# Transformer layers: windowed, axial and latent attention with norms and gates

A Trainium2 kernel in Tile, and a series of changes to it. Each change is traced through the code, then its result is given.

The kernel runs transformer layers over 1024 tokens and 256 context tokens, with activations kept feature-major in chunks of 128 partitions. Float32 operands are split into high and low float32r parts, and `mm3` adds three TensorE products per pair in PSUM. In the later attention, `attn_run` passes units through scores, maxima, exponentials, transposed probabilities and values, while `fill` advances generators that prepare or finish other work. `spine` chains the large matmul groups with NoSync edges, and a VectorE memset with Sync edges separates the two row groups that write `u.sr`. Tiles rotate through tagged slots in SBUF and PSUM, and waits derived from tile accesses order the engines and the DMA queues.

## The inputs

The reference program's inputs, by name, type and shape:

~~~text
x: float32 [1, 1024, 1024]
positions: int32 [1, 1024]
attn_norm: float32 [1, 1024]
w_in: float32 [1, 1024, 4352]
b_gate: float32 [1, 2048]
w_pool: float32 [1, 4, 256, 256]
pool_scale: float32 [1, 1024]
q_norm: float32 [1, 64]
k_norm: float32 [1, 64]
sinks: float32 [1, 16]
w_out: float32 [1, 1024, 1024]
ffn_norm: float32 [1, 1024]
w_up: float32 [1, 1024, 5632]
conv_w: float32 [1, 3, 5632]
conv_b: float32 [1, 5632]
w_down: float32 [1, 2816, 1024]
c_2: float32 [1, 1024]
ctx_2: float32 [1, 256, 1024]
c_ctx_2: float32 [1024]
l0_w_mod_2: float32 [1024, 3072]
l0_b_mod_2: float32 [3072]
l0_norm_2: float32 [1024]
l0_w_in_2: float32 [1024, 2560]
l0_q_norm_2: float32 [64]
l0_k_norm_2: float32 [64]
l0_w_out_2: float32 [1024, 1024]
l1_w_mod_2: float32 [1024, 3072]
l1_b_mod_2: float32 [3072]
l1_norm_2: float32 [1024]
l1_w_in_2: float32 [1024, 1696]
l1_kv_a_norm_2: float32 [256]
l1_w_kv_b_2: float32 [256, 2048]
l1_q_a_norm_2: float32 [384]
l1_w_q_b_2: float32 [384, 1536]
l1_q_norm_2: float32 [96]
l1_k_nope_norm_2: float32 [64]
l1_k_rope_norm_2: float32 [32]
l1_w_out_2: float32 [1024, 1024]
~~~

## The kernel

This version passes the check below. Parts that the changes do not touch are left out, as marked.

~~~python
from contextlib import ExitStack, nullcontext
import concourse.bass as bass
import concourse.tile as tile
from concourse import mybir
from concourse.masks import make_identity
F32 = mybir.dt.float32
F32R = mybir.dt.float32r
BF16 = mybir.dt.bfloat16
I32 = mybir.dt.int32
AF = mybir.ActivationFunctionType
ALU = mybir.AluOpType
AX = mybir.AxisListType
PSUM = bass.MemoryType.PSUM
DRAM = bass.MemoryType.DRAM
P = 128
D = 1024
S = 1024
L = 256
KD = D // P
EPS = 1e-6
NEG = -1.0e30
FF = 2816
NFF = FF // P
FF_CHUNKS = (4, 4, 4, 4, 3, 3)
WINDOWS = (2, 4, 8, 16)
CFG = [dict(order="s a0 a1 f v e0 e1 er f b0 b1 f c f", how="AADDA", p=5, pt=9, eng="PP"),
       dict(order="s a0 a1 f v e0 e1 er f b0 b1 f c f", how="AADDA", p=4, pt=9, eng="PPPP"),
       dict(step=512, spare=(1, 4, 7), stats=5, ctx=2, out=3, wlo=(3, 2, 4, 3, 3, 3, 0, 4), pri={}, pin=3, hold=(), fill=((2,) * 8, (2,) * 8), gates=((1, 1, 1, 1, 0, 1, 3, 1), (1,) * 8), eng0="DAPD", wv3=(1024, 2, 4), wv2=(512, 4, 6), w0=(512, 3, 4), wv1=(512, 2, 4), w4=(512, 3, 4), w2=(512, 2, 4), sq=("qt", "y1", "q"))]
RSQRT_MAGIC = float(0x5F1FFFF9)
SMALL1 = [
    ("n1", 8), ("b1q", 64), ("b1k", 64), ("sink", 16), ("bgate", 16), ("pscale", 8),
    ("n2", 8), ("cw", 132), ("cb", 44), ("l0n", 8), ("l0b", 24), ("l1n", 8), ("l1b", 24),
]
SMALL2 = [
    ("l0q", 64), ("l0qp", 64), ("l0k", 64), ("l0kp", 64),
]
# ... lines 37 to 40 left out
    def __init__(self):
        self.pts = {}
class Kernel:
    def __init__(self, ctx, tc, I, out, dbg=None):
        self.ctx, self.tc, self.nc, self.I, self.out = ctx, tc, tc.nc, I, out
        self.dbg = dbg or {}
        self.n = 0
        self.nsq = 2
# ... lines 49 to 52 left out
    def pri(self, key):
        n = CFG[2]["pri"].get(key)
        return self.tc.high_priority(n) if n else nullcontext()
    def t(self, pool, tag, shape, dt, bufs):
        self.n += 1
        return pool.tile(list(shape), dt, tag=tag, name=f"{tag}_{self.n}", bufs=bufs)
    def w2(self, tag, bufs, n=512, dt=F32):
        return self.t(self.B, tag, (P, n), dt, bufs)
    def sm(self, n, dt=F32):
        return self.t(self.SM, f"sm{n}", (P, n), dt, 24 if n <= 8 else 8)
    def ps(self, tag, dt=F32, shape=(P, 512)):
        return self.t(self.G, tag, shape, dt, self.gbufs[tag])
    def dram(self, name, shape, dt=F32):
        return self.DR.tile(list(shape), dt, tag=name, name=name, bufs=1)
# ... lines 67 to 69 left out
    def store(self, dst, src, key):
        queue = self.nc.gpsimd if key in CFG[2]["sq"] else self.nc.sync
        queue.dma_start(dst, src)
# ... lines 73 to 75 left out
    def split(self, hi, lo, src):
        self.nc.scalar.copy(hi, src)
        self.nc.vector.tensor_tensor(lo, src, hi.bitcast(F32), op=ALU.subtract)
# ... lines 79 to 109 left out
    def mm3(self, ps, pairs):
        nc = self.nc
        n = len(pairs)
        for i, ((lh, ll), (rh, rl)) in enumerate(pairs):
            nc.tensor.matmul(ps, lhsT=lh, rhs=rh, start=i == 0, stop=False)
            nc.tensor.matmul(ps, lhsT=lh, rhs=rl, start=False, stop=False)
            nc.tensor.matmul(ps, lhsT=ll, rhs=rh, start=False, stop=i == n - 1)
    def proj_fm(self, w, x, evac, order, K=KD, tag="GF", wtag="w"):
        for m, cs in order:
            wk = self.load_wk(w(m), K, P, wtag)
# ... lines 120 to 124 left out
    def rsqrt(self, src, n, mult, post=1.0):
        with self.pri("r"):
            return self.rsqrt_(src, n, mult, post)
    def rsqrt_(self, src, n, mult, post=1.0):
# ... lines 129 to 148 left out
        return stt(h, 5.0, y, ALU.add, ALU.mult)
    def norm_stats(self, xs, n, tag="GN"):
        with self.pri("n"):
            return self.norm_stats_(xs, n, tag)
    def norm_stats_(self, xs, n, tag="GN"):
        nc = self.nc
        nt = n // P
        acc = self.w2("nacc", 1)[:, :n]
        for k in range(KD):
# ... lines 158 to 160 left out
                sq = self.w2("nsq", self.nsq)[:, :n]
                nc.scalar.activation(sq, xs(k), AF.Square)
                nc.vector.tensor_tensor(acc, acc, sq, op=ALU.add)
        pm = self.ps(tag)
        for t in range(nt):
            nc.tensor.matmul(pm[:, t:t + 1], lhsT=acc[:, t * P:(t + 1) * P], rhs=self.ones[:, 0:1],
                             start=True, stop=True)
        r = self.rsqrt(pm[:, :nt], nt, 1.0 / D)
        dg = self.w2("nsq", self.nsq)[:, :n]
        nc.vector.tensor_tensor(dg.rearrange("p (t j) -> p t j", t=nt),
                                self.ident.unsqueeze(1).to_broadcast([P, nt, P]),
                                r.unsqueeze(2).to_broadcast([P, nt, P]), op=ALU.mult)
        pb = self.ps(tag)
        nc.tensor.matmul(pb[:, :n], lhsT=self.ones, rhs=dg, start=True, stop=True)
        rb = self.w2("nacc", 1)[:, :n]
        nc.scalar.copy(rb, pb[:, :n])
        return rb
    def norm_apply(self, rb, xs, n, outs, scale, shift=None, step=512, spare=()):
        with self.pri("a"):
            return self.norm_apply_(rb, xs, n, outs, scale, shift, step, spare)
    def norm_apply_(self, rb, xs, n, outs, scale, shift=None, step=512, spare=()):
        nc = self.nc
        tag, bufs = self.nh
        for c in range(0, n, step):
            cs = slice(c, min(n, c + step))
            for k in range(KD):
                hi, lo = (a[:, cs] for a in outs(k))
                h = self.w2(tag, bufs)[:, :cs.stop - c]
                nc.vector.scalar_tensor_tensor(h, xs(k)[:, cs], scale(k), rb[:, cs], ALU.mult, ALU.mult)
                if shift is None:
                    nc.scalar.copy(hi, h)
                    eng = nc.gpsimd if k in spare else nc.vector
                    eng.tensor_tensor(lo, h, hi.bitcast(F32), op=ALU.subtract)
                else:
                    nc.scalar.activation(hi, h, AF.Identity, bias=shift(k))
# ... lines 196 to 198 left out
    def load_small(self, pool, key, parts):
        n = sum(w for _, w in parts)
        tile_ = pool.tile([P, n], F32, name=key, bufs=1)
# ... lines 202 to 206 left out
    def setup(self):
        nc, tc, ctx = self.nc, self.tc, self.ctx
        self.C = ctx.enter_context(tc.tile_pool(name="C", bufs=1))
        self.SM = ctx.enter_context(tc.tile_pool(name="SM", bufs=24))
        self.DR = ctx.enter_context(tc.tile_pool(name="DR", bufs=1, space=DRAM))
        c = lambda shape, dt, name: self.C.tile(list(shape), dt, name=name)
# ... lines 213 to 227 left out
    def transpose_blocks(self, src, dst, tag, evac="act"):
        nc = self.nc
        for g0 in range(0, len(src), 4):
            g = min(4, len(src) - g0)
            pt = self.ps(tag, F32R)
            for i in range(g):
                nc.tensor.transpose(pt[:, i * P:(i + 1) * P], src[g0 + i], self.identr)
            s = pt[:, :g * P].bitcast(F32)
            d = dst[g0 // 4]
            if len(d.shape) == 3:
                s = s.rearrange("p (g j) -> p g j", g=g)
            if evac == "act":
                nc.scalar.copy(d, s)
            else:
                nc.vector.tensor_copy(d, s)
    def rope_tables_b1(self):
        nc, I = self.nc, self.I
        pool = self.KV
        c = lambda shape, dt, name: pool.tile(list(shape), dt, name=name, bufs=1)
# ... lines 247 to 309 left out
    def block1(self):
        nc, tc, I = self.nc, self.tc, self.I
        es = ExitStack()
        op = lambda name, side=None: es.enter_context(
            tc.tile_pool(name=name, bufs=1, side=side, reuse_waits="tile"))
# ... lines 315 to 321 left out
        self.G = es.enter_context(tc.tile_pool(name="G1", bufs=1, space=PSUM, reuse_waits="tile"))
        self.mask = self.KV.tile([P, 2, 256], F32, name="mask")
        self.load(self.mask, I["c_mask"])
        self.invcount = self.KV.tile([P, 4, 16], F32, name="invcount")
        self.load(self.invcount, I["c_inv"])
        self.y_d = self.dram("y_d", [KD, P, S])
        K = [[self.t(self.KV, f"K{kv}{p}", (P, S), F32R, 1) for p in range(2)] for kv in range(2)]
        V = [self.t(self.KV, f"V{kv}", (P, 8, 64), F32, 1) for kv in range(2)]
# ... lines 330 to 334 left out
        def x_first(k):
            x = self.t(self.T, "u", (P, 528), F32, 4)[:, :512] if k % 2 else self.t(self.T, "aa", (P, 512), F32, 4)
            self.load(x, I["xT"][k, :, 0:512])
            return x
        def make_h(rb, xs):
            H = [(self.t(self.H, "h", (P, 512), F32R, 16), self.t(self.H, "h", (P, 512), F32R, 16))
                 for _ in range(KD)]
            self.norm_apply(rb, xs, 512, lambda k: H[k], lambda k: self.so["n1"][:, k:k + 1], step=CFG[2]["step"],
                            spare=CFG[2]["spare"])
            return H
        self.nh = ("qa", 2)
        X = [x_first(k) for k in range(KD)]
        H = make_h(self.norm_stats(lambda k: X[k], 512, "GX"), lambda k: X[k])
        self.rope_tables_b1()
        for c in range(2):
            cs = slice(c * 512, c * 512 + 512)
            xtm = lambda k, t, H=H, c=c: tuple(a[:, (t - 4 * c) * P:(t - 4 * c + 1) * P] for a in H[k])
            xfm = lambda k, _, H=H: H[k]
            self.yy = {}
            self.keys_b1(c, xtm, K, V)
            fills = []
            gates = iter(())
            pend = []
            units = [(ch, u) for ch in range(4) for u in range(2)]
            stage, w, bts = {}, {}, {}
            def ahead(i):
                if i < len(units):
                    ch, u = units[i]
                    if u == 0:
                        w[ch] = self.load_wk(I["w_q"][ch], KD, 256, "v")
                    stage[i] = self.queries_b1(xtm, w[ch], 4 * c + 2 * u)
            ahead(0)
            ahead(1)
            for i, (ch, u) in enumerate(units):
                q1 = stage.pop(i)()
                if u == 0:
                    bt = self.t(self.T, "bt", (P, 2, 512), F32, 2)
                    fills.append(self.pool_branch(c, ch, xfm, carry, gates))
                for j in range(2):
                    t = 2 * u + j
                    back = self.window_front(ch, 4 * c + t, q1[:, 4 * j:4 * j + 4], K[ch // 2], V[ch // 2])
                    while pend:
                        pend.pop()()
                    self.advance(fills, CFG[2]["fill"][c][i])
                    pend.append(lambda back=back, bt=bt, t=t: back(bt, t))
                ahead(i + 2)
                if u == 1:
                    gates = self.attn_gate(c, ch, xfm, bt)
                if c == 0 and i == CFG[2]["stats"]:
                    rb = self.norm_stats(lambda k: x_load(k, 1), 512, "GX")
            self.advance(fills, 99)
            with tc.issue_after(self.score.ins) if c in CFG[2]["hold"] else nullcontext():
                next(gates), next(gates)
            if c == 0:
                X = {}
                def xs(k):
                    if k not in X:
                        X[k] = x_load(k, 1, ("x", "nsq")[k % 2])
                    return X[k]
                H = make_h(rb, xs)
# ... lines 395 to 398 left out
        es.close()
    def advance(self, gens, n):
        while gens and n:
            try:
                next(gens[0])
                n -= 1
            except StopIteration:
                gens.pop(0)
    def out_b1(self):
        nc, tc = self.nc, self.tc
        es = ExitStack()
        Yp = es.enter_context(tc.tile_pool(name="Y", bufs=1, reuse_waits="tile"))
        Y = {}
# ... lines 412 to 463 left out
    def ffn(self):
        nc, tc, I = self.nc, self.tc, self.I
        es = ExitStack()
        op = lambda name, side=None: es.enter_context(
            tc.tile_pool(name=name, bufs=1, side=side, reuse_waits="tile"))
        T = op("T2", "right")
# ... lines 470 to 531 left out
        return es, lambda c: down(*pend, (c,))
    def keys_b1(self, c, xtm, K, V):
        nc = self.nc
        w = self.load_wk(self.I["w_kv"], KD, 256, "v")
        for t0 in (4 * c, 4 * c + 2):
            ps_t = self.ps("GQ")
            self.pair_tm(ps_t, xtm, w, t0, 256)
            pv = ps_t.rearrange("p (t c) -> p t c", t=2)
            kc = self.w2("qb", 2)[:, :256]
            nc.scalar.copy(kc.rearrange("p (t c) -> p t c", t=2), pv[:, :, 0:128])
            kn = self.head_norm(kc, 4, 64, 1.0)
            kg = self.partial_rope_b1(kn, self.so["b1k"], t0, 2)
            src = kg.rearrange("p (h j) -> p h j", h=4).unsqueeze(2).to_broadcast([P, 4, 2, 64])
            hl = self.t(self.T, "qs", (P, 2, 4, 2, 64), F32R, 2)
            self.split(hl[:, 0], hl[:, 1], src)
            for kv in range(2):
                for part in range(2):
                    self.transpose_blocks(
                        [hl[:, part, t * 2 + kv].rearrange("p a j -> p (a j)") for t in range(2)],
                        [K[kv][part][:, t0 * P:(t0 + 2) * P]], "GX")
                vs = pv[:, :, 128 + kv * 64:192 + kv * 64]
                nc.scalar.copy(V[kv][:, t0:t0 + 2], vs)
    def queries_b1(self, xtm, w, t0):
        ps_t = self.ps("GQ")
        self.pair_tm(ps_t, xtm, w, t0, 256)
# ... lines 557 to 559 left out
        self.split(hl[:, :, 0, :], hl[:, :, 1, :], qg.rearrange("p (h j) -> p h j", h=8))
        def rest():
            q1 = self.t(self.T, "q1", (P, 8, P), F32R, 2)
            self.transpose_blocks([hl[:, i].rearrange("p a j -> p (a j)") for i in range(8)],
# ... lines 564 to 604 left out
        def gate(j):
            def ev_g(m, _, ps):
                tp = self.w2("tp", 4)
                nc.scalar.activation(tp, ps, AF.Tanh, bias=self.bg2[:, m:m + 1], scale=0.5)
                tps.append(tp)
            self.proj_fm(lambda m: I["w_g"][m], xfm, ev_g, [(2 * g + j, (0,))])
# ... lines 611 to 653 left out
    def window_front_(self, ch, n, q1, K, V):
# ... lines 655 to 684 left out
        for h in range(4):
            nc.gpsimd.tensor_scalar(p[:, h, :w], p[:, h, :w], rs[:, h:h + 1], 1.0, ALU.mult, ALU.mult)
        def back(bt, blk):
            po = self.ps("GO")
            order = (0, 2, 1, 3)
            for kt in kts:
                tp = self.ps("GX")
                for j, h in enumerate(order):
                    nc.tensor.transpose(tp[:, j * P:(j + 1) * P], p[:, h, kt * P:(kt + 1) * P], self.ident)
                pt = self.t(self.T, "pt", (P, 512), F32, 3)
                nc.scalar.copy(pt, tp)
                for a in range(2):
                    nc.tensor.matmul(po[64 * a:64 * a + 64, 0:256], lhsT=V[:, k0 + kt],
                                     rhs=pt[:, 256 * a:256 * a + 256], start=kt == 0, stop=kt == kts[-1])
            nc.vector.tensor_copy(bt[:, :, blk * P:(blk + 1) * P], po[:, 0:256].rearrange("p (m j) -> p m j", m=2))
        return back
    def edge(self, a, b, kind=mybir.DependencyClass.NoSync):
        self.tc.add_manual_dep(a, b.name, mybir.DependencyInfo(kind, mybir.DependencyReason.DATA), reason="order")
    def spine(self, group):
        bb, edge = self.nc.cur_bb.bb.instructions, self.edge
        ids = {id(i.ins) for i in group}
        first, pe = group[0].ins, group[0].ins.engine
        before = []
        for i in reversed(bb):
            if i is self.spine_last:
                break
            if i.engine == pe and id(i) not in ids:
                before.append(i)
        for i in before:
            if self.spine_last is not None:
                edge(i, self.spine_last)
            edge(first, i)
        if not before and self.spine_last is not None:
            edge(first, self.spine_last)
        for a, b in zip(group, group[1:]):
            edge(b.ins, a.ins)
        self.spine_last = group[-1].ins
    def scores(self, u):
        with self.pri("s"):
            return self.scores_(u)
    def scores_(self, u):
        nc = self.nc
        u.sr = self.ps("SR", shape=(P, 2, 256))
        u.s2 = [self.ps("S2", shape=(P, 1024)) for _ in range(2)]
        u.p = [None, None]
        for j, (q, k) in enumerate(u.rope):
            for c in range(2):
                nc.tensor.matmul(u.s2[j][:, c * 512:(c + 1) * 512], lhsT=q, rhs=k[:, c * 512:(c + 1) * 512],
                                 start=True, stop=False)
            mm = nc.tensor.matmul(u.sr[:, j], lhsT=q, rhs=k[:, S:S + L], start=j == 0, stop=False)
            if j == 0:
                first = mm.ins
            else:
                self.edge(mm.ins, first)
        group = []
        parts = ((0, 0), (0, 1), (1, 0))
        for pieces in zip((4, 0, 1, 2, 3), (0, 1, 2, 4, 3)):
            for i, (a, b) in enumerate(parts):
                for j, c in enumerate(pieces):
                    rows = slice(64 * j, 64 * j + 64)
                    o = u.sr[:, j] if c == 4 else u.s2[j][:, c * 256:(c + 1) * 256]
                    group.append(nc.tensor.matmul(o, lhsT=u.q[a][rows], rhs=u.k(b, c)[rows],
                                                  start=i == 0 and not u.rope,
                                                  stop=i == 2 and (not u.rope or c in (1, 3) or (c, j) == (4, 1))))
                    if c == 4 and j == 1 and i == 0:
                        self.edge(group[-1].ins, rest.ins, mybir.DependencyClass.Sync)
            if pieces[0] == 4:
                rest = nc.vector.memset(self.sm(1), 0.0)
                self.edge(rest.ins, group[-2].ins, mybir.DependencyClass.Sync)
        return group
    def maxima(self, u):
        with self.pri("s"):
            return self.maxima_(u)
    def maxima_(self, u):
        nc = self.nc
        nmb = self.sm(2)
        nc.vector.tensor_reduce(nmb, u.sr, axis=AX.X, op=ALU.max, negate=True)
        u.nm = []
        for j in range(2):
            nma = self.sm(1)
            nc.vector.tensor_reduce(nma, u.s2[j], axis=AX.X, op=ALU.max, negate=True)
            nm = self.sm(1)
            nc.vector.tensor_tensor(nm, nma, nmb[:, j:j + 1], op=ALU.min)
            u.nm.append(nm)
    def exp_rest(self, u, j):
        with self.pri("e"):
            return self.exp_rest_(u, j)
    def exp_rest_(self, u, j):
        self.nc.scalar.activation(u.p[j][:, u.n_main:u.n_main + 256], u.sr[:, j], AF.Exp, bias=u.nm[j],
                                  accum_out=u.sums[:, 1, u.col + j:u.col + j + 1])
    def exp_main(self, u, j):
        with self.pri("e"):
            return self.exp_main_(u, j)
    def exp_main_(self, u, j):
# ... lines 779 to 785 left out
    def attn_select(self):
        nc = self.nc
        e = self.t(self.T, "rt", (16, 2, P), F32, 1)[:, 0, 0:8]
        nc.vector.tensor_tensor(e, self.ident[0:16, 0:8], self.ident[0:16, 8:16], op=ALU.add)
        self.sel = self.t(self.T, "sel", (16, 4, 2, 64), F32R, 1)
        for a in range(2):
            nc.vector.tensor_copy(self.sel[:, :, a], e.rearrange("c (m a) -> c m a", a=2)[:, :, a:a + 1]
                                  .to_broadcast([16, 4, 64]))
    def attn_finish(self, sums, order, o, y):
        nc = self.nc
        tot = self.sm(16)
# ... lines 797 to 810 left out
        for i in range(2):
# ... lines 812 to 818 left out
            yield from y(i, o[:, cs])
    def probs(self, u, k0, kk, js):
        with self.pri("p"):
            return self.probs_(u, k0, kk, js)
    def probs_(self, u, k0, kk, js):
        nc = self.nc
        tp = self.ps("GX")
        for i in range(kk):
            for a, j in enumerate(js):
                o = (i * len(js) + a) * P
                nc.tensor.transpose(tp[:, o:o + P], u.p[j][:, (k0 + i) * P:(k0 + i + 1) * P], self.ident)
        pt = self.t(self.T, "pt", (P, 512), F32, self.ptbufs)
        if self.how[(k0 // 4) * 2 + js[0]] == "A":
            nc.scalar.copy(pt, tp)
        else:
            nc.vector.tensor_copy(pt, tp)
        for i in range(kk):
            for a, j in enumerate(js):
                o = (i * len(js) + a) * P
                u.pts[(k0 + i, j)] = pt[:, o:o + P]
    def values(self, u):
        with self.pri("v"):
            return self.values_(u)
    def values_(self, u):
        nkt = (u.n_main + 256) // P
        po = self.ps("GX")[:, 0:P]
        group = []
        for kt in range(nkt):
            for j in range(2):
                group.append(self.nc.tensor.matmul(po[64 * j:64 * j + 64], lhsT=u.v(kt, j), rhs=u.pts.pop((kt, j)),
                                                   start=kt == 0, stop=kt == nkt - 1))
        return group, lambda: u.back(po)
    def attn_step(self, nu, u, vu, fill):
        for o in self.order.split():
            if o == "f":
                fill()
            elif o == "s" and nu:
                self.spine(self.scores(nu))
                self.maxima(nu)
            elif o == "v" and vu:
                group, back = self.values(vu)
                self.spine(group)
                back()
            elif o == "er" and nu:
                self.exp_rest(nu, 0)
                self.exp_rest(nu, 1)
            elif o[0] == "e" and nu:
                self.exp_main(nu, int(o[1]))
            elif o[0] == "a" and u:
                self.probs(u, 0, 4, (int(o[1]),))
            elif o[0] == "b" and u:
                self.probs(u, 4, 4, (int(o[1]),))
            elif o == "c" and u:
                self.probs(u, 8, 2, (0, 1))
    def attn_cfg(self, c):
        self.order, self.how, self.pbufs, self.ptbufs, self.eng = (c[k] for k in ("order", "how", "p", "pt", "eng"))
    def attn_run(self, units, fill=lambda: None):
        self.spine_last = None
        q = [None] * 3
        for u in units:
            q = [u] + q[:2]
            self.attn_step(*q, fill)
        for _ in range(2):
            q = [None] + q[:2]
            self.attn_step(*q, fill)
    def axial_rope(self, qn, c, s, t0, nh, d, tag):
        nc = self.nc
# ... lines 886 to 898 left out
    def rope_gain(self, pool, cos, sin, g, gp, d, name):
        nc = self.nc
        c = pool.tile([P, 8, d], F32, name=name + "c", bufs=1)
        s = pool.tile([P, 8, d], F32, name=name + "s", bufs=1)
# ... lines 903 to 906 left out
    def h_tiles(self, pool, tag, n, bufs):
        out = []
        for _ in range(KD):
            hl = self.t(pool, tag, (P, 2, n), F32R, bufs)
            out.append((hl[:, 0], hl[:, 1]))
        return out
# ... lines 913 to 915 left out
    def l0_proj(self, H0, hc, make_h1, pools):
# ... lines 917 to 924 left out
        def keys(x, w, t0, ctx):
# ... lines 926 to 940 left out
            self.split(hi, lo, srcb)
            def rest():
                for g in range(4):
                    for part, hl in enumerate((hi, lo)):
# ... lines 945 to 947 left out
            lag.append(rest)
        def values(x, w, t0, ctx):
            ps = self.ps("GQ")
            self.pair_tm(ps, x, w, t0, 256)
            kt = 8 if ctx else t0
            pv = ps.rearrange("p (t h d) -> p t h d", t=2, h=4)
            nc.scalar.copy(self.V[:, kt:kt + 2], pv)
        def queries(g):
            def f(x, w, t0, ctx):
# ... lines 957 to 972 left out
                self.split(*parts, qg.rearrange("p t h d -> p (t h) d") if ctx
                           else qg.rearrange("p t (m a) d -> p (t m) a d", a=2))
                def rest():
                    q1 = self.t(self.T, "q1", (P, 2, 512), F32R, 2)
                    self.transpose_blocks([hl[:, i].rearrange("p a j -> p (a j)") for i in range(8)],
# ... lines 978 to 981 left out
            return f
        chunks = [("w_k", keys), ("w_v", values)] + [(("w_q", g), queries(g)) for g in range(4)]
        def src(nm):
            return I["l0_" + nm] if isinstance(nm, str) else I["l0_w_q"][nm[1]]
        def tm(units):
            w = self.load_wk(src(chunks[0][0]), KD, 256, "v")
            for i, (_, f) in enumerate(chunks):
                for j, (x, t0, ctx) in enumerate(units):
                    if j == len(units) - 1 and i + 1 < len(chunks):
                        nxt = self.load_wk(src(chunks[i + 1][0]), KD, 256, "v")
                    f(x, w, t0, ctx)
                    while len(lag) > 2:
                        lag.pop(0)()
                w = nxt
        def view(H):
            return lambda k, t: tuple(a[:, (t % 4) * P:(t % 4 + 1) * P] for a in H[k])
        def gate(c, H, fill=lambda: None):
            def evac(m, _, ps):
                n = ps.shape[-1]
                th = self.w2("qc", 1)[:, :n]
                nc.scalar.activation(th, ps, AF.Tanh, scale=0.5)
                gs = self.w2("gs", 1)[:, :n]
                nc.vector.scalar_tensor_tensor(gs, th, 1.0, ps, ALU.add, ALU.mult)
                self.store(self.g_d[m, :, c * 512:c * 512 + n], gs, "g")
            for m in range(8):
                self.proj_fm(lambda m: I["l0_w_g"][m], lambda k, _: H[k], evac, [(m, (c,))], wtag="v")
                if m and lag:
                    lag.pop(0)()
                fill()
        u_ctx = [(view(hc), 0, True)]
        u0 = [(view(H0), 0, False), (view(H0), 2, False)]
        gate(2, hc)
        tm(u_ctx + u0)
        Y = self.h_tiles(self.HP, "hc", 256, 8)
        gen = [self.l0_ctx(Y)]
        gate(0, H0, lambda: self.advance(gen, CFG[2]["ctx"]))
        H1 = make_h1()
        self.advance(gen, 99)
        out = [self.l0_out(2, lambda k, _: Y[k], lambda: self.w2("x", 2), "GF", "v")]
        self.advance(out, CFG[2]["out"])
        u1 = [(view(H1), 4, False), (view(H1), 6, False)]
        tm(u1)
        gate(1, H1, lambda: self.advance(out, 1))
    def l0_ctx(self, Y):
        nc = self.nc
        units = [(m, t) for m in range(8) for t in range(2)]
        st = {}
        def front(i):
            m, t = units[i]
            g, hp = m // 2, m % 2
            if hp == 0 and t == 0:
                self.cq = self.t(self.T, "q1", (P, 2, 512), F32R, 2)
                nc.gpsimd.dma_start(self.cq, self.q_d[8:10, g].rearrange("t p j -> p t j"))
            ps = self.ps("GQ").rearrange("p (j k) -> p j k", j=2)
            for j in range(2):
                for part in range(2):
                    nc.tensor.matmul(ps[:, j], lhsT=self.cq[:, t, (2 * hp + j) * P:(2 * hp + j + 1) * P],
                                     rhs=self.Kc[g][:, part], start=part == 0, stop=part == 1)
            nm = self.sm(2)
            nc.vector.tensor_reduce(nm, ps, axis=AX.X, op=ALU.max, negate=True)
            p = self.w2("qa", 2).rearrange("p (j k) -> p j k", j=2)
# ... lines 1043 to 1050 left out
        def turn(i):
# ... lines 1052 to 1059 left out
            st[i] = pt
        def back(i):
            m, t = units[i]
            pt = st.pop(i)
            po = self.ps("GQ")[:, 0:P]
            for k in range(2):
                for j in range(2):
                    o = (2 * k + j) * P
                    nc.tensor.matmul(po[64 * j:64 * j + 64], lhsT=self.V[:, 8 + k, m // 2], rhs=pt[:, o:o + P],
                                     start=k == 0, stop=k == 1)
            if t == 0:
                self.co = self.t(self.T, "co", (P, 256), F32, 2)
            nc.vector.tensor_copy(self.co[:, t * P:(t + 1) * P], po)
            if t == 1:
                gs = self.t(self.T, "cg", (P, 256), F32, 2)
                self.load(gs, self.g_d[m, :, S:S + L])
                nc.gpsimd.tensor_tensor(gs, gs, self.co, op=ALU.mult)
                self.split(*Y[m], gs)
# ... lines 1078 to 1085 left out
    def l0_attn(self):
        nc, I = self.nc, self.I
        def units():
            for qt in range(8):
# ... lines 1090 to 1096 left out
                if qt in (0, 4):
                    Y = [self.t(self.YP, "y", (P, 2, 512), F32R, 8) for _ in range(8)]
                for g in range(4):
                    q1 = self.t(self.T, "q1", (P, 4, P), F32R, 3)
                    nc.gpsimd.dma_start(q1, self.q_d[qt, g].rearrange("p (h j) -> p h j", h=4))
                    for hp in range(2):
# ... lines 1103 to 1109 left out
                        u.sums, u.col = sums, 2 * m
                        def back(po, m=m, gs=gs, o=o, sums=sums, qt=qt, Y=Y):
                            nc.vector.tensor_tensor(o[:, m * P:(m + 1) * P], po, gs[:, m * P:(m + 1) * P], op=ALU.mult)
                            if m < 7:
                                return
                            def y(i, v):
                                v = v.rearrange("p (m j) -> p m j", m=4)
                                sl = slice((qt % 4) * P, (qt % 4 + 1) * P)
                                for k in range(4):
                                    yh, yl = (Y[4 * i + k][:, a, sl] for a in range(2))
                                    self.high(self.eng[0], yh, v[:, k])
                                    self.engine(self.eng[1]).tensor_tensor(yl, v[:, k], yh.bitcast(F32), op=ALU.subtract)
                                    if k % 2:
                                        yield
                            while fills:
                                self.advance(fills, 1)
                            fills.append(self.attn_finish(sums, "p (i m a) -> p i m a", o, y))
                            if qt == 3:
                                fills.append(self.l0_out(0, lambda k, _: (Y[k][:, 0], Y[k][:, 1]), y_x, pin=pins[0]))
                            elif qt == 7:
                                self.Y = Y
# ... lines 1131 to 1136 left out
        self.advance(fills, 99)
    def l0_out(self, c, y, x_tile, tag="GX", wtag="w", pin=None):
        nc, I = self.nc, self.I
        gate = self.mod[0][1 if c == 2 else 0]
# ... lines 1141 to 1157 left out
    def l1_proj(self, H0, hc, make_h1, right, tabs):
# ... lines 1159 to 1163 left out
        def latents(x, w, t0, ctx):
# ... lines 1165 to 1200 left out
            dst = self.KR[:, S:S + L] if ctx else self.KR[:, t0 * P:(t0 + 2) * P]
            self.transpose_blocks([rs[:, i].rearrange("p a j -> p (a j)") for i in range(2)], [dst], "GX")
        def q_latent(x, w, t0, ctx):
            ss = self.sm(2)
            pss = []
            for i in range(2):
                ps = self.ps("GQ")[:, 0:384]
                self.mm3(ps, [(x(k, t0 + i), w[k]) for k in range(KD)])
                sq = self.w2("qa", 2)
# ... lines 1210 to 1212 left out
            for i in range(2):
# ... lines 1214 to 1216 left out
                self.split(hl[:, 0], hl[:, 1], qn)
                q6 = self.t(self.T, "qn", (P, 6, P), F32R, 5)
                self.transpose_blocks([hl[:, a // 3, (a % 3) * P:(a % 3 + 1) * P] for a in range(6)],
                                      [q6[:, 0:4], q6[:, 4:6]], "GX")
                qn_tiles[t0 + i] = q6
        def queries(ch, w, t0):
            ss = self.sm(8)
            pss = []
            for i in range(2):
                ps = self.ps("GX" if t0 % 4 else "GQ")[:, 0:384]
                q6 = qn_tiles[t0 + i]
                self.mm3(ps, [((q6[:, k], q6[:, 3 + k]), w[k]) for k in range(3)])
                sq = self.w2("qa", 2)[:, 0:384]
                nc.scalar.activation(sq, ps, AF.Square)
                nc.vector.tensor_reduce(ss[:, 4 * i:4 * i + 4], sq.rearrange("p (h j) -> p h j", h=4),
                                        axis=AX.X, op=ALU.add)
                pss.append(ps)
            r = self.rsqrt(ss, 8, 1.0 / 96, 96.0 ** -0.5)
            qf = self.t(self.T, "qf", (P, 2, 4, 96), F32, 2)
# ... lines 1236 to 1245 left out
        def view(H):
            return lambda k, t: tuple(a[:, (t % 4) * P:(t % 4 + 1) * P] for a in H[k])
        def gate(c, H):
            def evac(m, _, ps):
                th = self.w2("qc", 1)
                nc.scalar.activation(th, ps, AF.Tanh, scale=0.5)
                gs = self.w2("gs", 2)
                nc.vector.scalar_tensor_tensor(gs, th, 1.0, ps, ALU.add, ALU.mult)
                self.store(self.g1_d[m, :, c * 512:c * 512 + 512], gs, "g1")
            for m in range(8):
                self.proj_fm(lambda m: I["l1_w_g"][m], lambda k, _: H[k], evac, [(m, (c,))])
                yield
# ... lines 1258 to 1279 left out
    def l1_heads(self, hp):
        nc, I = self.nc, self.I
        K2 = self.t(self.T, "k2", (P, 2, S + L), F32R, 2)
        V2 = self.t(self.T, "v2", (P, 10, 2, 64), F32, 3)
        w = self.load_wk(I["l1_w_kvb"][hp], 2, 256)
        kg = self.t(self.T, "kg", (P, 5, 4, 64), F32, 1)
        ss = self.sm(20)
        for u in range(5):
            ps = self.ps("GX")
            kvn = self.KVN[u]
            for i in range(2):
                self.mm3(ps[:, i * 256:(i + 1) * 256],
                         [(tuple(kvn[:, 2 * a + k, i * P:(i + 1) * P] for a in range(2)), w[k]) for k in range(2)])
            pv = ps.rearrange("p (a d) -> p a d", a=4)
            nc.scalar.copy(kg[:, u], pv[:, :, 0:64])
            nc.scalar.copy(V2[:, 2 * u:2 * u + 2].rearrange("p t h d -> p (t h) d"), pv[:, :, 64:128])
            sq = self.t(self.T, "ka", (P, 4, 64), F32, 1)
            nc.scalar.activation(sq, kg[:, u], AF.Square)
            nc.vector.tensor_reduce(ss[:, 4 * u:4 * u + 4], sq, axis=AX.X, op=ALU.add)
            yield
        r = self.rsqrt(ss, 20, 1.0 / 64)
        yield
        yield
        def split_k(us):
            hls = []
            for u in us:
                rb = r[:, 4 * u:4 * u + 4].unsqueeze(2).to_broadcast([P, 4, 64])
                self.engine(self.eng[0]).tensor_tensor(kg[:, u], kg[:, u], rb, op=ALU.mult)
                hl = self.t(self.T, "kc", (P, 2, 4, 64), F32R, 4)
                self.high(self.eng[1], hl[:, 0], kg[:, u])
                self.engine(self.eng[2]).tensor_tensor(hl[:, 1], kg[:, u], hl[:, 0].bitcast(F32), op=ALU.subtract)
                hls.append((u, hl))
            return hls
        def stack_k(hls):
            for u, hl in hls:
                pt = self.ps("GX", F32R)
                for i in range(2):
                    for t in range(2):
                        nc.tensor.transpose(pt[:, (2 * i + t) * P:(2 * i + t + 1) * P],
                                            hl[:, i, 2 * t:2 * t + 2].rearrange("p h d -> p (h d)"), self.identr)
                nc.scalar.copy(K2[:, :, u * 256:(u + 1) * 256], pt.bitcast(F32).rearrange("p (i j) -> p i j", i=2))
        hls = []
        for u in range(8):
            if u < 5:
                hls += split_k((u,))
            if u >= 3:
                stack_k(hls[u - 3:u - 2])
            yield
        self.heads[hp] = (K2, V2) + self.heads.get(hp, ())
    def l1_queries(self, hp):
        nc = self.nc
        qf = self.t(self.T, "qh", (P, 8, 2, 96), F32, 1)
        o = (hp % 2) * 192
        self.load(qf, self.qt_d[hp // 2, :, :, o:o + 192].rearrange("t p (h j) -> p t h j", h=2))
        qq = [self.t(self.T, "q", (P, 8, P), F32R, 8) for _ in range(4)]
        parts = []
        for quarter in range(4):
            ts = slice(2 * quarter, 2 * quarter + 2)
            s1 = self.t(self.T, "s1", (P, 2, 2, 2, 64), F32R, 4)
            s3 = self.t(self.T, "s3", (P, 2, 2, 2, 2, 32), F32R, 4)
            qr = qf[:, ts, :, 64:96].unsqueeze(3).to_broadcast([P, 2, 2, 2, 32])
            for hi, lo, x in ((s1[:, 0], s1[:, 1], qf[:, ts, :, 0:64]), (s3[:, :, :, :, 0], s3[:, :, :, :, 1], qr)):
                self.high(self.eng[1], hi, x)
                self.engine(self.eng[3]).tensor_tensor(lo, x, hi.bitcast(F32), op=ALU.subtract)
            parts.append(([s1[:, i].rearrange("p t h d -> p t (h d)") for i in range(2)]
                          + [s3[:, :, h].rearrange("p t a b d -> p t (a b d)") for h in range(2)]))
            yield
        for half in range(2):
            ts = slice(4 * half, 4 * half + 4)
            for i in range(4):
                self.transpose_blocks([parts[2 * half + t // 2][i][:, t % 2] for t in range(4)], [qq[i][:, ts]], "GX")
                if half == 1 and i == 3:
                    self.heads[hp] = self.heads.get(hp, ()) + (qq,)
                yield
    def l1_attn(self):
        nc = self.nc
        self.heads = {}
        nxt = []
        self.attn_select()
        eng, self.eng = self.eng, CFG[2]["eng0"]
        self.advance([self.l1_queries(0), self.l1_heads(0)], 99)
        self.eng = eng
        def units():
            for hp in range(8):
                K2, V2, Q = self.heads[hp]
                gs = self.t(self.T, "gs", (P, S), F32, 1)
                self.load(gs, self.g1_d[hp])
                o = self.t(self.T, "oo", (P, S), F32, 2)
                sums = self.attn_sums()
                for qt in range(8):
                    u = Unit()
                    u.q, u.rope = [Q[i][:, qt] for i in range(2)], [(Q[2 + h][:, qt], self.KR) for h in range(2)]
                    u.k = lambda i, c, K2=K2: K2[:, i, c * 256:c * 256 + 256]
                    u.n_main = S
                    u.v = lambda kt, h, V2=V2: V2[:, kt, h]
                    u.sums, u.col = sums, 2 * qt
                    def back(po, qt=qt, o=o, gs=gs, hp=hp, sums=sums):
                        nc.vector.tensor_tensor(o[:, qt * P:(qt + 1) * P], po, gs[:, qt * P:(qt + 1) * P], op=ALU.mult)
                        if qt < 7:
                            return
                        def y(i, v):
                            self.store(self.y1_d[hp, :, 512 * i:512 * i + 512], v, "y1")
                            yield
                        nxt.insert(0, self.attn_finish(sums, "p (i m a) -> p i m a", o, y))
                    u.back = back
                    yield u
                    if qt == 0 and hp < 7:
                        nxt.extend([self.l1_heads(hp + 1), self.l1_queries(hp + 1)])
                self.advance(nxt, 99)
        self.attn_run(units(), lambda: self.advance(nxt, 1))
        self.advance(nxt, 99)
    def l1_out(self):
        nc, I = self.nc, self.I
        Y = {}
# ... lines 1394 to 1409 left out
def build(tc, I, out, dbg=None, stage=9):
    with ExitStack() as ctx:
        kk = Kernel(ctx, tc, I, out, dbg)
        pool = lambda name, side=None, **kw: tc.tile_pool(name=name, bufs=1, side=side, reuse_waits="tile", **kw)
# ... lines 1414 to 1515 left out
        def make_h(c):
            H = kk.h_tiles(hp, "h", 512, 8)
            kk.mod_norm(1, 0, loader(kk.x3_d, c * 512, 512), 512, H)
            return H
# ... lines 1520 to 1569 left out
def layout(inp):
    import numpy as np
    f = np.float32
    A = {}
    ar = {k: np.asarray(v) for k, v in inp.items()}
    def cols(v):
        return v.reshape(-1, P).T
    def bc(v):
        return np.broadcast_to(v.reshape(1, -1), (P, v.size))
    def fm(w):
        k, m = w.shape
        return w.reshape(k // P, P, m // P, P).transpose(2, 1, 0, 3).reshape(m // P, P, k)
    def tm(w):
        k, n = w.shape
        return w.reshape(k // P, P, n).transpose(1, 0, 2).reshape(P, -1)
# ... lines 1585 to 1645 left out
def kernel(**inputs):
# ... lines 1647 to 1651 left out
    I = {k: nc.dram_tensor("in_" + k, v.shape, mybir.dt.from_np(v.dtype), kind="ExternalInput").ap()
         for k, v in arrays.items()}
    out = nc.dram_tensor("out_x", (KD, P, S), F32, kind="ExternalOutput").ap()
# ... lines 1655 to 1660 left out
~~~

## The check

Each version is built for the chip and then run in the instruction-level simulator with its race detector on. The run must end, and the outputs must be finite and agree with the reference within bounds. A version can fail by a data race (a PSUM bank conflict among them), a semaphore race, a deadlock, NaN or inf, wrong values, a read of memory that it has not written, or a refusal by the build. The simulator fills memory that was never written with NaN and refuses most reads of bytes that still belong to an earlier tile. Tile gives a tile its slot at its first write; tiles of one tag take their slots in the order in which the code first writes them, while other ready work may be reordered; a deadlock over slots is found when the kernel is built.

## Change 1, to the kernel above

~~~diff
--- before.py
+++ after.py
@@ -167,7 +167,7 @@
                              start=True, stop=True)
         r = self.rsqrt(pm[:, :nt], nt, 1.0 / D)
         dg = self.w2("nsq", self.nsq)[:, :n]
-        nc.vector.tensor_tensor(dg.rearrange("p (t j) -> p t j", t=nt),
+        self.norm_dg = nc.vector.tensor_tensor(dg.rearrange("p (t j) -> p t j", t=nt),
                                 self.ident.unsqueeze(1).to_broadcast([P, nt, P]),
                                 r.unsqueeze(2).to_broadcast([P, nt, P]), op=ALU.mult)
         pb = self.ps(tag)
@@ -344,14 +344,18 @@
             return H
         self.nh = ("qa", 2)
         X = [x_first(k) for k in range(KD)]
-        H = make_h(self.norm_stats(lambda k: X[k], 512, "GX"), lambda k: X[k])
-        self.rope_tables_b1()
+        rb = self.norm_stats(lambda k: X[k], 512, "GX")
+        first = self.norm_dg
+        H = make_h(rb, lambda k: X[k])
+        with tc.issue_after(first.ins):
+            self.rope_tables_b1()
         for c in range(2):
             cs = slice(c * 512, c * 512 + 512)
             xtm = lambda k, t, H=H, c=c: tuple(a[:, (t - 4 * c) * P:(t - 4 * c + 1) * P] for a in H[k])
             xfm = lambda k, _, H=H: H[k]
             self.yy = {}
-            self.keys_b1(c, xtm, K, V)
+            with tc.issue_after(first.ins):
+                self.keys_b1(c, xtm, K, V)
             fills = []
             gates = iter(())
             pend = []
@@ -363,8 +367,9 @@
                     if u == 0:
                         w[ch] = self.load_wk(I["w_q"][ch], KD, 256, "v")
                     stage[i] = self.queries_b1(xtm, w[ch], 4 * c + 2 * u)
-            ahead(0)
-            ahead(1)
+            with tc.issue_after(first.ins):
+                ahead(0)
+                ahead(1)
             for i, (ch, u) in enumerate(units):
                 q1 = stage.pop(i)()
                 if u == 0:
~~~

The change keeps the first `norm_dg` instruction and traces `rope_tables_b1` once, and `keys_b1`, `ahead(0)` and `ahead(1)` for both values of `c`, inside `tc.issue_after(first.ins)`. Two things are to be checked: whether `first.ins` can always issue without waiting on any vector instruction now queued behind it, and whether every tile those blocks read is still ordered by its own data dependency, since the added edges are NoSync.

`norm_stats_` traces the squares, the sums into `acc`, the `pm` matmuls, `self.rsqrt` and then the write of `dg`, all before the first block opens. `dg` reads `self.ident` and `r`. It takes a slot of tag `nsq`, whose `sq` tiles are read by the earlier `nc.vector.tensor_tensor(acc, acc, sq, op=ALU.add)`. `first = self.norm_dg` is taken directly after this call, before the statistics inside the loop replace the attribute. Everything `first` needs is therefore older than the blocks, and every added edge points backwards. `H` comes from `rb`, copied from `pb`, whose `rhs` is `dg`, so work on `H` already followed `first`. For `c` = 1 the edges name an instruction issued long before.

An edge adds issue order on VectorE and removes no tracked access. In `keys_b1` ScalarE writes `kc` from `pv`, `split` writes both halves of `hl`, and the transposes read them; each read still waits for its write. The closure run by `stage.pop(i)()` lies outside the blocks and gets no edge, yet it reads `hl`, whose write by `split` orders it.

Verdict: it passes the check.

Result: the version passed the check.

## Change 2, to the kernel above

~~~diff
--- before.py
+++ after.py
@@ -1005,13 +1005,13 @@
                 self.store(self.g_d[m, :, c * 512:c * 512 + n], gs, "g")
             for m in range(8):
                 self.proj_fm(lambda m: I["l0_w_g"][m], lambda k, _: H[k], evac, [(m, (c,))], wtag="v")
-                if m and lag:
+                while lag:
                     lag.pop(0)()
                 fill()
         u_ctx = [(view(hc), 0, True)]
         u0 = [(view(H0), 0, False), (view(H0), 2, False)]
+        tm(u_ctx + u0)
         gate(2, hc)
-        tm(u_ctx + u0)
         Y = self.h_tiles(self.HP, "hc", 256, 8)
         gen = [self.l0_ctx(Y)]
         gate(0, H0, lambda: self.advance(gen, CFG[2]["ctx"]))
~~~

The change runs `tm(u_ctx + u0)` before `gate(2, hc)` and makes `gate` drain all of `lag` after each projection instead of one entry after all but the first. Two things are to be checked: whether every read of `hc` by `gate(2, hc)` precedes the reuse of its slots by `Y`, and whether the drained closures and `gate` take their rotating tiles in an order whose slots can be released.

`hc` is read by `tm(u_ctx + u0)` through `view(hc)` and by `gate(2, hc)` through `lambda k, _: H[k]`. Both are traced before `Y = self.h_tiles(self.HP, "hc", 256, 8)`. `Y` is first written by `self.split(*Y[m], gs)` in `l0_ctx`, which advances only from `gate(0, H0, ...)` onwards. A slot passes on after all accessors of its earlier tile, so the reads by `gate(2, hc)` precede the reuse. Its stores to `g_d` start at column 2 * 512 = 1024 = `S`, and they too are traced before the load of `self.g_d[m, :, S:S + L]`.

`while len(lag) > 2` leaves at most two closures after `tm`, and `gate(2, hc)` runs them after its `m` = 0 projection. A query closure requests `q1`, of two slots, and transposes an `hl` that `split` wrote inside `tm`. The uses of `w` in `tm` precede the weight loads of `gate` under tag `v`. In `evac`, the single `qc` slot is freed by `scalar_tensor_tensor` and the single `gs` slot by the store. The `q1` requests of `tm(u_ctx + u0)` now all precede `self.cq`, and those of `tm(u1)` follow the end of `gen`, so no holder waits for a later request.

Verdict: it passes the check.

Result: the version passed the check.

## Change 3, on top of change 2

~~~diff
--- before.py
+++ after.py
@@ -23,8 +23,8 @@
 NFF = FF // P
 FF_CHUNKS = (4, 4, 4, 4, 3, 3)
 WINDOWS = (2, 4, 8, 16)
-CFG = [dict(order="s a0 a1 f v e0 e1 er f b0 b1 f c f", how="AADDA", p=5, pt=9, eng="PP"),
-       dict(order="s a0 a1 f v e0 e1 er f b0 b1 f c f", how="AADDA", p=4, pt=9, eng="PPPP"),
+CFG = [dict(order="e0 e1 er f f a0 a1 f b0 b1 c f s", how="ADAAD", p=5, pt=8, eng="PP"),
+       dict(order="e0 e1 er f f a0 a1 f b0 b1 c f s", how="ADAAD", p=4, pt=8, eng="PPPP"),
        dict(step=512, spare=(1, 4, 7), stats=5, ctx=2, out=3, wlo=(3, 2, 4, 3, 3, 3, 0, 4), pri={}, pin=3, hold=(), fill=((2,) * 8, (2,) * 8), gates=((1, 1, 1, 1, 0, 1, 3, 1), (1,) * 8), eng0="DAPD", wv3=(1024, 2, 4), wv2=(512, 4, 6), w0=(512, 3, 4), wv1=(512, 2, 4), w4=(512, 3, 4), w2=(512, 2, 4), sq=("qt", "y1", "q"))]
 RSQRT_MAGIC = float(0x5F1FFFF9)
 SMALL1 = [
@@ -738,19 +738,17 @@
                 self.edge(mm.ins, first)
         group = []
         parts = ((0, 0), (0, 1), (1, 0))
-        for pieces in zip((4, 0, 1, 2, 3), (0, 1, 2, 4, 3)):
+        for pieces in zip((4, 0, 1, 2, 3), (0, 1, 2, 3, 4)):
             for i, (a, b) in enumerate(parts):
                 for j, c in enumerate(pieces):
                     rows = slice(64 * j, 64 * j + 64)
                     o = u.sr[:, j] if c == 4 else u.s2[j][:, c * 256:(c + 1) * 256]
                     group.append(nc.tensor.matmul(o, lhsT=u.q[a][rows], rhs=u.k(b, c)[rows],
-                                                  start=i == 0 and not u.rope,
-                                                  stop=i == 2 and (not u.rope or c in (1, 3) or (c, j) == (4, 1))))
-                    if c == 4 and j == 1 and i == 0:
-                        self.edge(group[-1].ins, rest.ins, mybir.DependencyClass.Sync)
-            if pieces[0] == 4:
-                rest = nc.vector.memset(self.sm(1), 0.0)
-                self.edge(rest.ins, group[-2].ins, mybir.DependencyClass.Sync)
+                                                  start=i == 0 and not u.rope, stop=i == 2))
+                    if c == 4 and j == 0:
+                        rest = group[-1].ins
+                    elif c == 4 and i == 0:
+                        self.edge(group[-1].ins, rest, mybir.DependencyClass.Sync)
         return group
     def maxima(self, u):
         with self.pri("s"):
@@ -848,28 +846,33 @@
                 group.append(self.nc.tensor.matmul(po[64 * j:64 * j + 64], lhsT=u.v(kt, j), rhs=u.pts.pop((kt, j)),
                                                    start=kt == 0, stop=kt == nkt - 1))
         return group, lambda: u.back(po)
-    def attn_step(self, nu, u, vu, fill):
+    def attn_step(self, nu, u, bu, fill):
         for o in self.order.split():
             if o == "f":
                 fill()
-            elif o == "s" and nu:
-                self.spine(self.scores(nu))
-                self.maxima(nu)
-            elif o == "v" and vu:
-                group, back = self.values(vu)
-                self.spine(group)
-                back()
-            elif o == "er" and nu:
-                self.exp_rest(nu, 0)
-                self.exp_rest(nu, 1)
-            elif o[0] == "e" and nu:
-                self.exp_main(nu, int(o[1]))
-            elif o[0] == "a" and u:
-                self.probs(u, 0, 4, (int(o[1]),))
-            elif o[0] == "b" and u:
-                self.probs(u, 4, 4, (int(o[1]),))
-            elif o == "c" and u:
-                self.probs(u, 8, 2, (0, 1))
+            elif o == "er" and u:
+                self.exp_rest(u, 0)
+                self.exp_rest(u, 1)
+            elif o[0] == "e" and u:
+                self.exp_main(u, int(o[1]))
+            elif o[0] == "a" and bu:
+                self.probs(bu, 0, 4, (int(o[1]),))
+            elif o[0] == "b" and bu:
+                self.probs(bu, 4, 4, (int(o[1]),))
+            elif o == "c" and bu:
+                self.probs(bu, 8, 2, (0, 1))
+            elif o == "s":
+                group = self.scores(nu) if nu else []
+                back = None
+                if bu:
+                    more, back = self.values(bu)
+                    group += more
+                if group:
+                    self.spine(group)
+                if nu:
+                    self.maxima(nu)
+                if back:
+                    back()
     def attn_cfg(self, c):
         self.order, self.how, self.pbufs, self.ptbufs, self.eng = (c[k] for k in ("order", "how", "p", "pt", "eng"))
     def attn_run(self, units, fill=lambda: None):
@@ -1223,7 +1226,7 @@
             ss = self.sm(8)
             pss = []
             for i in range(2):
-                ps = self.ps("GX" if t0 % 4 else "GQ")[:, 0:384]
+                ps = self.ps("GQ")[:, 0:384]
                 q6 = qn_tiles[t0 + i]
                 self.mm3(ps, [((q6[:, k], q6[:, 3 + k]), w[k]) for k in range(3)])
                 sq = self.w2("qa", 2)[:, 0:384]
@@ -1325,7 +1328,7 @@
             if u >= 3:
                 stack_k(hls[u - 3:u - 2])
             yield
-        self.heads[hp] = (K2, V2) + self.heads.get(hp, ())
+        self.heads[hp] = (K2, V2)
     def l1_queries(self, hp):
         nc = self.nc
         qf = self.t(self.T, "qh", (P, 8, 2, 96), F32, 1)
@@ -1349,7 +1352,7 @@
             for i in range(4):
                 self.transpose_blocks([parts[2 * half + t // 2][i][:, t % 2] for t in range(4)], [qq[i][:, ts]], "GX")
                 if half == 1 and i == 3:
-                    self.heads[hp] = self.heads.get(hp, ()) + (qq,)
+                    self.heads[hp] += (qq,)
                 yield
     def l1_attn(self):
         nc = self.nc
@@ -1357,7 +1360,7 @@
         nxt = []
         self.attn_select()
         eng, self.eng = self.eng, CFG[2]["eng0"]
-        self.advance([self.l1_queries(0), self.l1_heads(0)], 99)
+        self.advance([self.l1_heads(0), self.l1_queries(0)], 99)
         self.eng = eng
         def units():
             for hp in range(8):
~~~

The change reorders the attention pipeline, joins scores and values into one spine group, and replaces the memset between the `u.sr` halves with a direct Sync edge between matmuls. Two things are to be checked: whether that edge alone keeps the two row groups' writes to the bank of `u.sr` apart, and whether the `p`, `pt`, `SR` and `S2` slots can be released in the new order.

`u.sr` has shape `(P, 2, 256)`: 2 * 256 * 4 = 2048 bytes per partition, exactly one PSUM bank. For `j` = 0 the operands lie in partitions 0 to 63, for `j` = 1 in 64 to 127, and both write all 128 output partitions of that bank. Counting `group` from 0, the last write of `u.sr[:, 0]` is position 4 and the first write of `u.sr[:, 1]` is position 25. `self.edge(group[-1].ins, rest, mybir.DependencyClass.Sync)` joins these two, and both ends are PE instructions. Between two PE matmuls this edge gives issue order and no semaphore wait. The trip through VectorE is gone. The Trainium skill's "PSUM — Partial Sum Buffer" says that different row tiles cannot access one bank at the same time and that software must synchronize them. Position 25 waits for no completion of position 4, so the two writes race.

The slots form no circle: `e0 e1 er` read `u.sr` and `u.s2` before the next scores, and `values` frees a unit's five `pt` tiles of eight in the same step.

Verdict: it fails with a data race.

Result: the version failed with a data race.

~~~text
PsumBankConflict: PSUM bank conflict (core 0): PE WRITE(SR_4183_18539) and the earlier PE WRITE(SR_4183_18539) both use PSUM bank 0, partitions 0-31, and nothing orders them: the earlier instruction is PE instruction #9214 and engine PE is only synchronized with PE instructions through #9161. PSUM collision: two Tensor Engine matmuls from different row tiles (stationary operands at SBUF partitions 0 and 64, tiling mode 64x128) write the same PSUM bank quadrant (partitions 0-127 and 0-127) without ordering. The PE array runs different row tiles of one tiling mode concurrently; on trn2 this is NRT error 1004 (PSUM_COLLISION) at 4 or more fp32 columns per matmul and silently wrong sums at 1-2 columns. Order the two with a semaphore wait, or put them on different banks. (neuron-cc's scheduler fences such pairs, in a pass concourse does not run; Tile serializes the accesses to each PSUM bank.)
[cut]
~~~

## Change 4, on top of change 2

~~~diff
--- before.py
+++ after.py
@@ -23,8 +23,8 @@
 NFF = FF // P
 FF_CHUNKS = (4, 4, 4, 4, 3, 3)
 WINDOWS = (2, 4, 8, 16)
-CFG = [dict(order="s a0 a1 f v e0 e1 er f b0 b1 f c f", how="AADDA", p=5, pt=9, eng="PP"),
-       dict(order="s a0 a1 f v e0 e1 er f b0 b1 f c f", how="AADDA", p=4, pt=9, eng="PPPP"),
+CFG = [dict(order="e0 e1 er f f a0 a1 f b0 b1 c f s", how="ADAAD", p=5, pt=8, eng="PP"),
+       dict(order="e0 e1 er f f a0 a1 f b0 b1 c f s", how="ADAAD", p=4, pt=8, eng="PPPP"),
        dict(step=512, spare=(1, 4, 7), stats=5, ctx=2, out=3, wlo=(3, 2, 4, 3, 3, 3, 0, 4), pri={}, pin=3, hold=(), fill=((2,) * 8, (2,) * 8), gates=((1, 1, 1, 1, 0, 1, 3, 1), (1,) * 8), eng0="DAPD", wv3=(1024, 2, 4), wv2=(512, 4, 6), w0=(512, 3, 4), wv1=(512, 2, 4), w4=(512, 3, 4), w2=(512, 2, 4), sq=("qt", "y1", "q"))]
 RSQRT_MAGIC = float(0x5F1FFFF9)
 SMALL1 = [
@@ -738,7 +738,7 @@
                 self.edge(mm.ins, first)
         group = []
         parts = ((0, 0), (0, 1), (1, 0))
-        for pieces in zip((4, 0, 1, 2, 3), (0, 1, 2, 4, 3)):
+        for pieces in zip((4, 0, 1, 2, 3), (0, 1, 2, 3, 4)):
             for i, (a, b) in enumerate(parts):
                 for j, c in enumerate(pieces):
                     rows = slice(64 * j, 64 * j + 64)
@@ -848,28 +848,33 @@
                 group.append(self.nc.tensor.matmul(po[64 * j:64 * j + 64], lhsT=u.v(kt, j), rhs=u.pts.pop((kt, j)),
                                                    start=kt == 0, stop=kt == nkt - 1))
         return group, lambda: u.back(po)
-    def attn_step(self, nu, u, vu, fill):
+    def attn_step(self, nu, u, bu, fill):
         for o in self.order.split():
             if o == "f":
                 fill()
-            elif o == "s" and nu:
-                self.spine(self.scores(nu))
-                self.maxima(nu)
-            elif o == "v" and vu:
-                group, back = self.values(vu)
-                self.spine(group)
-                back()
-            elif o == "er" and nu:
-                self.exp_rest(nu, 0)
-                self.exp_rest(nu, 1)
-            elif o[0] == "e" and nu:
-                self.exp_main(nu, int(o[1]))
-            elif o[0] == "a" and u:
-                self.probs(u, 0, 4, (int(o[1]),))
-            elif o[0] == "b" and u:
-                self.probs(u, 4, 4, (int(o[1]),))
-            elif o == "c" and u:
-                self.probs(u, 8, 2, (0, 1))
+            elif o == "er" and u:
+                self.exp_rest(u, 0)
+                self.exp_rest(u, 1)
+            elif o[0] == "e" and u:
+                self.exp_main(u, int(o[1]))
+            elif o[0] == "a" and bu:
+                self.probs(bu, 0, 4, (int(o[1]),))
+            elif o[0] == "b" and bu:
+                self.probs(bu, 4, 4, (int(o[1]),))
+            elif o == "c" and bu:
+                self.probs(bu, 8, 2, (0, 1))
+            elif o == "s":
+                group = self.scores(nu) if nu else []
+                back = None
+                if bu:
+                    more, back = self.values(bu)
+                    group += more
+                if group:
+                    self.spine(group)
+                if nu:
+                    self.maxima(nu)
+                if back:
+                    back()
     def attn_cfg(self, c):
         self.order, self.how, self.pbufs, self.ptbufs, self.eng = (c[k] for k in ("order", "how", "p", "pt", "eng"))
     def attn_run(self, units, fill=lambda: None):
@@ -1223,7 +1228,7 @@
             ss = self.sm(8)
             pss = []
             for i in range(2):
-                ps = self.ps("GX" if t0 % 4 else "GQ")[:, 0:384]
+                ps = self.ps("GQ")[:, 0:384]
                 q6 = qn_tiles[t0 + i]
                 self.mm3(ps, [((q6[:, k], q6[:, 3 + k]), w[k]) for k in range(3)])
                 sq = self.w2("qa", 2)[:, 0:384]
@@ -1325,7 +1330,7 @@
             if u >= 3:
                 stack_k(hls[u - 3:u - 2])
             yield
-        self.heads[hp] = (K2, V2) + self.heads.get(hp, ())
+        self.heads[hp] = (K2, V2)
     def l1_queries(self, hp):
         nc = self.nc
         qf = self.t(self.T, "qh", (P, 8, 2, 96), F32, 1)
@@ -1349,7 +1354,7 @@
             for i in range(4):
                 self.transpose_blocks([parts[2 * half + t // 2][i][:, t % 2] for t in range(4)], [qq[i][:, ts]], "GX")
                 if half == 1 and i == 3:
-                    self.heads[hp] = self.heads.get(hp, ()) + (qq,)
+                    self.heads[hp] += (qq,)
                 yield
     def l1_attn(self):
         nc = self.nc
@@ -1357,7 +1362,7 @@
         nxt = []
         self.attn_select()
         eng, self.eng = self.eng, CFG[2]["eng0"]
-        self.advance([self.l1_queries(0), self.l1_heads(0)], 99)
+        self.advance([self.l1_heads(0), self.l1_queries(0)], 99)
         self.eng = eng
         def units():
             for hp in range(8):
~~~

The change reorders the attention pipeline, joins scores and values into one spine group, and moves the second `u.sr` piece last, keeping the memset between the halves. Two things are to be checked: whether the memset's Sync edges still separate both row groups' writes to the bank of `u.sr`, and whether the merged group and the `p`, `pt`, `SR` and `S2` slots leave no circular wait.

After the pair `(4, 0)` the group holds six matmuls, and `group[-2]` is position 4, the last write of `u.sr[:, 0]`. `rest` on VectorE has a Sync edge to it; position 25, the first write of `u.sr[:, 1]`, has a Sync edge to `rest.ins`. Both edges cross engines, so both become semaphore waits. Positions 27 and 29 use the same row tile as 25. `u.s2[0]` and `u.s2[1]` are separate two-bank tiles, one per row group. Where position 25 starts a sum, it clears only bits, as the Trainium skill's "PSUM — Partial Sum Buffer" states, and `u.sr[:, 0]` is finished.

`e0 e1 er` read the `SR` and `S2` tiles of `u` before `s` requests those of `nu`. Two `u.p` tiles each for `u` and `bu` make four, within `p` = 4 or 5. `pt` needs five per unit of eight slots; older ones are freed by the previous group's values. The memset needs only position 4 and an `sm1` slot, so the group proceeds. `l1_heads(0)`, 15 yields, ends before `l1_queries(0)`, 12 yields, within 99, so `+=` finds `(K2, V2)`.

Verdict: it passes the check.

Result: the version passed the check.
